# Query-weight staging regrouped into eight two-block buffers, one per head, with the expert ring given six early slots

A Trainium2 kernel in raw Bass, reviewed for correctness before it was run.

## The reference

~~~python
import math
import jax, jax.numpy as jnp
from jax import lax
import numpy as np
D_MODEL = 2048
BATCH = 1
SEQ = 256
DEPTH = 1
DEC_BATCH = 8
DEC_SEQ = 1
PAST_LEN = 2048
PAGE_SIZE = 128
GLA_HEADS = 4
GLA_DK = (D_MODEL // 2) // GLA_HEADS
GLA_DV = D_MODEL // GLA_HEADS
GLA_RANK = 16
GLA_TAU = 16
GLA_CHUNK = 64
CONV_DIM = D_MODEL
CONV_WIDTH = 3
PEER_HEADS = 8
N_KEYS = 128
N_EXPERTS = N_KEYS * N_KEYS
PEER_TOPK = 16
DQ_HALF = 128
PEER_BLOCK = 128
EPS = 1e-6
W_IN_WIDTHS = (GLA_HEADS * GLA_DK, GLA_HEADS * GLA_DK, GLA_HEADS * GLA_DV, GLA_HEADS * GLA_DV,
               GLA_RANK, CONV_DIM, CONV_DIM, CONV_DIM, D_MODEL, D_MODEL)
D_IN = sum(W_IN_WIDTHS)
kernel_name = "gla_shortconv_peer_hybrid_step"
def rmsnorm(x, g):
    xf = x.astype(jnp.float32)
    xf = xf * lax.rsqrt(jnp.mean(xf * xf, axis=-1, keepdims=True) + EPS)
    return (xf * g.astype(jnp.float32)).astype(x.dtype)
def gla_chunked(q, k, v, loga, s0):
    B, L, H, DK = q.shape
    DV = v.shape[-1]
    C = math.gcd(L, GLA_CHUNK)
    n = L // C
    def to_chunks(t):
        return t.astype(jnp.float32).reshape(B, n, C, H, t.shape[-1]).transpose(1, 0, 3, 2, 4)
    qs, ks, vs, gs = to_chunks(q), to_chunks(k), to_chunks(v), to_chunks(loga)
    causal = jnp.tril(jnp.ones((C, C), dtype=bool))
    def step(S, inp):
        qc, kc, vc, gc = inp
        b = jnp.cumsum(gc, axis=2)
        diff = b[:, :, :, None, :] - b[:, :, None, :, :]
        decay = jnp.exp(jnp.where(causal[None, None, :, :, None], diff, -jnp.inf))
        attn = jnp.einsum('bhid,bhjd,bhijd->bhij', qc, kc, decay)
        o = (jnp.einsum('bhij,bhjv->bhiv', attn, vc)
             + jnp.einsum('bhid,bhdv->bhiv', qc * jnp.exp(b), S))
        bl = b[:, :, -1:, :]
        S_new = (jnp.exp(bl[:, :, 0, :])[..., None] * S
                 + jnp.einsum('bhjd,bhjv->bhdv', kc * jnp.exp(bl - b), vc))
        return S_new, o
    S_fin, o = lax.scan(step, s0.astype(jnp.float32), (qs, ks, vs, gs))
    o = o.transpose(1, 0, 3, 2, 4).reshape(B, L, H, DV)
    return o.astype(q.dtype), S_fin.astype(s0.dtype)
def peer(h, w_query, sub_keys, expert_u, expert_v):
    B, L, D = h.shape
    T = B * L
    ht = h.reshape(T, D)
    q = (ht @ w_query).reshape(T, PEER_HEADS, 2, DQ_HALF)
    s1 = jnp.einsum('thd,nd->thn', q[:, :, 0], sub_keys[0]).astype(jnp.float32)
    s2 = jnp.einsum('thd,nd->thn', q[:, :, 1], sub_keys[1]).astype(jnp.float32)
    v1, i1 = lax.top_k(s1, PEER_TOPK)
    v2, i2 = lax.top_k(s2, PEER_TOPK)
    cand = (v1[..., :, None] + v2[..., None, :]).reshape(T, PEER_HEADS, PEER_TOPK * PEER_TOPK)
    cidx = (i1[..., :, None] * N_KEYS + i2[..., None, :]).reshape(T, PEER_HEADS, PEER_TOPK * PEER_TOPK)
    top, pos = lax.top_k(cand, PEER_TOPK)
    idx = jnp.take_along_axis(cidx, pos, axis=-1)
    g = jax.nn.softmax(top, axis=-1).astype(h.dtype)
    blk = math.gcd(T, PEER_BLOCK)
    nb = T // blk
    def one_block(args):
        xb, ib, gb = args
        u = jnp.take(expert_u, ib, axis=0)
        a = jnp.einsum('thkd,td->thk', u, xb)
        w = gb * jax.nn.gelu(a, approximate=False)
        vg = jnp.take(expert_v, ib, axis=0)
        return jnp.einsum('thk,thkd->td', w, vg)
    out = lax.map(one_block, (ht.reshape(nb, blk, D),
                              idx.reshape(nb, blk, PEER_HEADS, PEER_TOPK),
                              g.reshape(nb, blk, PEER_HEADS, PEER_TOPK)))
    return out.reshape(B, L, D)
def layer(x, s_gla, s_conv, norm1_g, w_in, w_alpha_up, b_alpha, gla_norm_g, conv_w, conv_b,
          w_out, norm2_g, w_query, sub_keys, expert_u, expert_v):
    B, L, _ = x.shape
    h = rmsnorm(x, norm1_g)
    p = h @ w_in
    points = []
    acc = 0
    for w in W_IN_WIDTHS[:-1]:
        acc += w
        points.append(acc)
    q, k, v, r, alr, cb, cc, cx, ga, gb = jnp.split(p, points, axis=-1)
    loga = jax.nn.log_sigmoid((alr @ w_alpha_up + b_alpha).astype(jnp.float32)) / GLA_TAU
    q = q.reshape(B, L, GLA_HEADS, GLA_DK) * (GLA_DK ** -0.5)
    k = k.reshape(B, L, GLA_HEADS, GLA_DK)
    v = v.reshape(B, L, GLA_HEADS, GLA_DV)
    loga = loga.reshape(B, L, GLA_HEADS, GLA_DK)
    o, s_gla_new = gla_chunked(q, k, v, loga, s_gla)
    o = rmsnorm(o, gla_norm_g.reshape(GLA_HEADS, GLA_DV))
    y_a = jax.nn.silu(r) * o.reshape(B, L, GLA_HEADS * GLA_DV)
    u = cc * cx
    buf = jnp.concatenate([s_conv.astype(u.dtype), u], axis=1)
    z = conv_b
    for j in range(CONV_WIDTH):
        z = z + buf[:, j:j + L] * conv_w[j]
    y_b = cb * z
    s_conv_new = buf[:, L:]
    m = jax.nn.sigmoid(ga) * y_a + jax.nn.sigmoid(gb) * y_b
    x = x + m @ w_out
    x = x + peer(rmsnorm(x, norm2_g), w_query, sub_keys, expert_u, expert_v)
    return x, s_gla_new, s_conv_new.astype(s_conv.dtype)
def setup_inputs(seed: int = 0) -> dict:
    key = jax.random.key(seed)
    ks = jax.random.split(key, 20)
    nrm = jax.random.normal
    f32 = jnp.float32
    return {
        "x_prompt": nrm(ks[0], (BATCH, SEQ, D_MODEL), f32),
        "x_sample": nrm(ks[1], (DEC_BATCH, DEC_SEQ, D_MODEL), f32),
        "state_gla": 0.5 * nrm(ks[2], (DEPTH, DEC_BATCH, GLA_HEADS, GLA_DK, GLA_DV), f32),
        "state_conv": nrm(ks[3], (DEPTH, DEC_BATCH, CONV_WIDTH - 1, CONV_DIM), f32),
        "norm1_g": 1.0 + 0.02 * nrm(ks[4], (DEPTH, D_MODEL), f32),
        "w_in": nrm(ks[5], (DEPTH, D_MODEL, D_IN), f32) * D_MODEL ** -0.5,
        "w_alpha_up": nrm(ks[6], (DEPTH, GLA_RANK, GLA_HEADS * GLA_DK), f32) * GLA_RANK ** -0.5,
        "b_alpha": 1.0 + 0.1 * nrm(ks[7], (DEPTH, GLA_HEADS * GLA_DK), f32),
        "gla_norm_g": 1.0 + 0.02 * nrm(ks[8], (DEPTH, GLA_HEADS * GLA_DV), f32),
        "conv_w": nrm(ks[9], (DEPTH, CONV_WIDTH, CONV_DIM), f32) * CONV_WIDTH ** -0.5,
        "conv_b": 0.02 * nrm(ks[10], (DEPTH, CONV_DIM), f32),
        "w_out": nrm(ks[11], (DEPTH, D_MODEL, D_MODEL), f32) * D_MODEL ** -0.5,
        "norm2_g": 1.0 + 0.02 * nrm(ks[12], (DEPTH, D_MODEL), f32),
        "w_query": nrm(ks[13], (DEPTH, D_MODEL, PEER_HEADS * 2 * DQ_HALF), f32) * D_MODEL ** -0.5,
        "sub_keys": nrm(ks[14], (DEPTH, 2, N_KEYS, DQ_HALF), f32) * DQ_HALF ** -0.5,
        "expert_u": nrm(ks[15], (DEPTH, N_EXPERTS, D_MODEL), f32) * D_MODEL ** -0.5,
        "expert_v": 0.1 * nrm(ks[16], (DEPTH, N_EXPERTS, D_MODEL), f32),
        "norm_f_g": 1.0 + 0.02 * nrm(ks[17], (D_MODEL,), f32),
    }
def reference(x_prompt, x_sample, state_gla, state_conv, norm1_g, w_in, w_alpha_up, b_alpha,
              gla_norm_g, conv_w, conv_b, w_out, norm2_g, w_query, sub_keys, expert_u, expert_v,
              norm_f_g):
    xp, xs = x_prompt, x_sample
    zero_gla = jnp.zeros((BATCH, GLA_HEADS, GLA_DK, GLA_DV), state_gla.dtype)
    zero_conv = jnp.zeros((BATCH, CONV_WIDTH - 1, CONV_DIM), state_conv.dtype)
    gla_p, conv_p, gla_s, conv_s = [], [], [], []
    for l in range(DEPTH):
        wts = (norm1_g[l], w_in[l], w_alpha_up[l], b_alpha[l], gla_norm_g[l], conv_w[l], conv_b[l],
               w_out[l], norm2_g[l], w_query[l], sub_keys[l], expert_u[l], expert_v[l])
        xp, sg, sc = layer(xp, zero_gla, zero_conv, *wts)
        gla_p.append(sg)
        conv_p.append(sc)
        xs, sg, sc = layer(xs, state_gla[l], state_conv[l], *wts)
        gla_s.append(sg)
        conv_s.append(sc)
    y_prompt = rmsnorm(xp, norm_f_g)
    y_sample = rmsnorm(xs, norm_f_g)
    return (y_prompt, y_sample, jnp.stack(gla_p), jnp.stack(conv_p), jnp.stack(gla_s), jnp.stack(conv_s))
_drawn_inputs = setup_inputs
def setup_inputs(seed=0):
    import zlib
    import numpy as np
    out = dict(_drawn_inputs(seed))
    spreads = {}
    factors = {'gla_norm_g': 8.0, 'conv_b': 5.646, 'norm2_g': 8.0, 'norm_f_g': 2.823}
    for name, (base, spread) in spreads.items():
        noise = np.random.default_rng([zlib.crc32(name.encode()), seed]).standard_normal(out[name].shape)
        drawn = base * np.exp(spread * noise) if base else spread * noise
        out[name] = __import__('jax').numpy.asarray(drawn.astype(out[name].dtype))
    for name, factor in factors.items():
        out[name] = (out[name] * factor).astype(out[name].dtype)
    return out
~~~

## The kernel before

This version passed the check below.

Parts that the change does not touch are left out, as marked.

~~~python
from contextlib import ExitStack
import concourse.bass as bass
from concourse import mybir
F32 = mybir.dt.float32
F32R = mybir.dt.float32r
U32 = mybir.dt.uint32
ALU = mybir.AluOpType
ACT = mybir.ActivationFunctionType
AX_X = mybir.AxisListType.X
P = 128
EPS = 1e-6
CHUNK = 128
TAU = 16.0
ONE = 1
NEG_BIG = -3.0e38
def hybrid_step(nc, x_prompt, x_sample, state_gla, state_conv, norm1_g, w_in, w_alpha_up, b_alpha,
                gla_norm_g, conv_w, conv_b, w_out, norm2_g, w_query, sub_keys, expert_u, expert_v,
                norm_f_g, y_prompt, y_sample, gla_prompt, conv_prompt, gla_sample, conv_sample):
    D = x_prompt.shape[2]
    TP, TS = x_prompt.shape[1], x_sample.shape[0]
    T = TP + TS
    KT = D // P
    H, DK, DV = state_gla.shape[2:]
    KD = DK // P
    HV = DV // P
    RANK = w_alpha_up.shape[1]
    NKEY = sub_keys.shape[2]
    PH, TOPK = 8, 16
    assert T == 2 * P + TS and KD == 2 and HV == 4 and TS * TOPK == P and NKEY == P
    COL_K = H * DK
    COL_V = 2 * H * DK
    COL_R = COL_V + H * DV
    COL_ALR = COL_R + H * DV
    COL_CB = COL_ALR + RANK
    COL_CC, COL_CX, COL_GA, COL_GB = (COL_CB + D * j for j in (1, 2, 3, 4))
    SIX = (COL_R, COL_GA, COL_CB, COL_CC, COL_CX, COL_GB)
    B_Q, B_K, B_V, B_SIX = 1, 1 + H * KD, 1 + 2 * H * KD, 1 + 2 * H * KD + KT
    SIX_PER_HEAD = 2 * 6 * 2
    B_OUT = B_SIX + H * SIX_PER_HEAD
    B_QRY = B_OUT + KT
    B_END = B_QRY + 2 * PH
    N_PAR = 5 * H + 3
    N_CONSTS, N_LATE_CONSTS = 22, 12
    N_LINKS = 17
    POSTS = 2 * 4 * 2
# ... lines 46 to 60 left out
    with ExitStack() as ctx:
        top = (nc.sbuf_base + 63) // 64 * 64
        where = [top]
        def sb_at(name, shape, dt, at):
            return nc.alloc_sbuf_tensor_at(name, shape, dt, offset=at)
        def room(nbytes):
# ... lines 67 to 69 left out
            return at
        def size(shape):
            n = 4
            for s in shape[1:]:
# ... lines 74 to 77 left out
        def sem(name):
            return ctx.enter_context(nc.semaphore(name))
# ... lines 80 to 108 left out
        v_tok = sb_at("v_tok", [P, 3, D], F32, at_tok)
        x2_tok = sb_at("x2_tok", [P, 3, D], F32, at_tok)
        at_head = where[0]
        v_h = sb("v_h", [P, 2, DV])
        q_h = sb("q_h", [P, KD, T])
        k_h = sb("k_h", [P, KD, T])
        la_h = sb("la_h", [P, KD, T])
        la_tmp = sb_at("la_tmp", [P, H * KD, T], F32, at_head)
        cols = sb("cols", [P, H * KD, 8])
        cols_h = sb("cols_h", [P, KD, 8])
# ... lines 119 to 129 left out
        S = sb("S", [P, KD, DV])
# ... lines 131 to 133 left out
        at_ring = room(4 * 4 * DV)
        s_ring = [sb_at(f"s_ring{s}", [P, DV], F32, at_ring + 4 * s * DV) for s in range(4)]
        sq_junk = sb_at("sq_junk", [P, D], F32, at_ring)
        q_sel = sb("q_sel", [P, KD, TS, TS])
        v_row = [sb(f"v_row{s}", [P, DV]) for s in range(2)]
# ... lines 139 to 145 left out
        u_rows = sb("u_rows", [P, HV * P])
        wau = sb_at("wau", [P, H * DK], F32, at_gate)
        prow = sb_at("prow", [P, P], F32, at_head)
        krow = sb_at("krow", [P, 2, P], F32, at_head + 512)
        crow = sb_at("crow", [P, D], F32, at_head + 2048)
        alr = sb_at("alr", [P, T], F32, at_gate + size([P, HV, T]))
        stage = [sb_at(f"stage{s}", [P, T], F32, at_head + 1056 * s) for s in range(2)]
        bank = [ctx.enter_context(nc.psum_tensor(f"bank{b}", [P, 512], F32)) for b in range(8)]
        ACC, MISC, OB, KV0, KV1, OS = 0, 2, 3, 4, 5, 6
        xn_tok = sb_at("xn_tok", [P, 3, D], F32, at_qk)
        x2_junk = sb_at("x2_junk", [P, D], F32, at_act)
        assert at_qk + size([P, 3, D]) + size([P, P]) <= at_tok
        where[0] = at_head + 2112
        h2T = sb("h2T", [P, KT, T])
        at_h2T = at_head + 2112
        spread = sb("spread", [P, P])
        same_j = sb_at("same_j", [P, P], F32, at_qk + size([P, 3, D]))
        q_s = sb("q_s", [P, 2, PH, TS])
        sc = sb("sc", [P, 2, PH, 2, NKEY])
# ... lines 165 to 173 left out
        key_sel = sb("key_sel", [P, 2, TOPK])
        soft = sb("soft", [P, TOPK])
        soft_s = sb("soft_s", [P, 1])
        soft_r = sb("soft_r", [P, 1])
        rstd_hj = sb("rstd_hj", [P, 2])
        pick_j = sb("pick_j", [P, PH, TS])
        picks = sb("picks", [P, 2, TOPK])
        wide = sb("wide", [P, 2, PH, TOPK])
        own = sb("own", [P, 2, PH, TOPK])
        own_s = sb("own_s", [P, 2, PH])
        N_BLK = 2 * PH
        idx_all = sb("idx_all", [P, N_BLK * TOPK], U32)
        g_all = sb("g_all", [P, N_BLK * TOPK])
        w_all = sb("w_all", [P, N_BLK * TOPK])
        idx_s = sb("idx_s", [P, PH], U32)
        g_s = sb("g_s", [P, PH])
        w_s = sb("w_s", [P, PH])
        N_DIAG = 8
        diag = [sb(f"diag{s}", [P, P]) for s in range(N_DIAG)]
        diag_s = [sb(f"diag_s{s}", [P, TS]) for s in range(PH)]
        RING = 8
        ring_at = [at_act + s * size([P, D]) for s in range(4)] + [at_w + s * size([P, D]) for s in range(4)]
        ring = [sb_at(f"ring{s}", [P, D], F32, at) for s, at in enumerate(ring_at)]
        g_row = sb("g_row", [P, D])
        wslot = [sb_at(f"wslot{s}", [P, KT, P], F32, at_w + s * size([P, D])) for s in range(4)]
        xslot = [sb_at(f"xslot{s}", [P, KT, P], F32, at_qk + s * size([P, D])) for s in range(3)]
        xs_rep = sb_at("xs_rep", [P, D], F32, at_h2T)
        gf_row = sb_at("gf_row", [P, D], F32, at_h2T + size([P, D]))
        y_tok = x2_tok
        S_U, S_V = 10, 12
        ROWS = 3
        QUERIES = {1: (5, 6), 2: (7,)}
        def on_pe(g, s):
            return s % 2 == 0 if g < N_BLK - 1 else s % 3 == 0 and s < 15
        ORDER = (0, 2, 1)
        def sum_bank(t):
            return 0 if t == 1 else 4
        U_, V_, US_, VS_ = "u", "v", "us", "vs"
        turn_of, done_at = {}, {}
        n_by = {"dot": 0, "dve": 0, "pe": 0}
        order_of = []
        for g in range(N_BLK + 1):
            for s in range(TOPK):
                if g < N_BLK:
                    order_of.append((U_, g, s, "dot"))
                if g > 0:
                    order_of.append((V_, g - 1, s, "pe" if on_pe(g - 1, s) else "dve"))
                if g == S_U and s % 2:
                    order_of.append((US_, 0, s // 2, "dot"))
                if g == S_V and s % 2:
                    order_of.append((VS_, 0, s // 2, "pe"))
        for n, (kind, g, s, who) in enumerate(order_of):
            n_by[who] += 1
            turn_of[kind, g, s] = n
            done_at[n] = (who, n_by[who])
        diag_free = [done_at[n][1] for n, (kind, _, _, who) in enumerate(order_of) if kind == V_ and who == "pe"]
        SMALL, FEW = 16, 4
        slot_of = [n % FEW if n < SMALL else n % RING for n in range(len(order_of))]
        before = [max((z for z in range(max(n - 2 * RING, 0), n) if slot_of[z] == slot_of[n]), default=None)
                  for n in range(len(order_of))]
        nth_in_slot = [slot_of[:n].count(slot_of[n]) for n in range(len(order_of))]
        def ring_slot(kind, g, s):
            return slot_of[turn_of[kind, g, s]]
        def landed(kind, g, s):
            return 16 * (nth_in_slot[turn_of[kind, g, s]] + 1)
        def eaten(kind, g, s):
            return done_at[turn_of[kind, g, s]][1]
        v_dram = nc.dram_tensor("v_samples", [TS, D], F32, kind="Internal").ap()
        consts = sem("consts")
        x_in = [sem(f"x_in{t}") for t in range(3)]
        par_in = sem("par_in")
        conv_in = sem("conv_in")
        keys_in = sem("keys_in")
        wau_in = sem("wau_in")
        par_T = sem("par_T")
        par_ready = sem("par_ready")
        raw_in = [sem(f"raw_in{s}") for s in range(4)]
        hi_done = sem("hi_done")
        lo_done = sem("lo_done")
        mm_done = sem("mm_done")
        acc_read = sem("acc_read")
        post_done = sem("post_done")
# ... lines 256 to 295 left out
        u_read = sem("u_read")
        u_out = sem("u_out")
        chain = sem("chain")
        m_ready = sem("m_ready")
        granted = sem("granted")
        conv_copy = sem("conv_copy")
        x2_in = sem("x2_in")
        cleared = sem("cleared")
        soft_in = sem("soft_in")
        soft_e = sem("soft_e")
        spread_mm = sem("spread_mm")
        retrieved = sem("retrieved")
        row_in = sem("row_in")
        h2_ready = sem("h2_ready")
        rep_mm = sem("rep_mm")
        rep_ready = sem("rep_ready")
        ring_in = [sem(f"ring_in{s}") for s in range(RING)]
        u_used = sem("u_used")
        pe_used = sem("pe_used")
        dve_used = sem("dve_used")
        q_s_ready = sem("q_s_ready")
        xslot_in = [sem(f"xslot_in{s}") for s in range(3)]
        wslot_in = [sem(f"wslot_in{s}") for s in range(4)]
        h2_turned = sem("h2_turned")
        h2T_ready = sem("h2T_ready")
        sc_mm = sem("sc_mm")
        sc_ready = sem("sc_ready")
        rstd_ready = sem("rstd_ready")
        pick_ready = sem("pick_ready")
        wide_ready = sem("wide_ready")
        s_scores = sem("s_scores")
        s_picked = sem("s_picked")
        gelu_done = sem("gelu_done")
        w_ready = sem("w_ready")
        ws_gelu = sem("ws_gelu")
        ws_ready = sem("ws_ready")
        diag_ready = sem("diag_ready")
        diag_s_ready = sem("diag_s_ready")
        sum_ready = sem("sum_ready")
        y_sum = sem("y_sum")
        y_ss = sem("y_ss")
        y_mean = sem("y_mean")
        y_root = sem("y_root")
        y_rstd = sem("y_rstd")
        y_ready = sem("y_ready")
        y_out = sem("y_out")
        from_one = (head_done, post_done, decayed, o_mm, o_tr, u_out, os_mm, attn_mm,
                    kv_ready, S_out, o_ready, acc_read, k_read, attn_ready, s_new, oT_ready, u_read)
        block = ctx.enter_context(nc.Block())
        def m_at(k):
            return k // 4 * 2 + k % 4 // 2 * (KT // 2) + k % 2
        def kv_at(m):
            return kv_even if m % KD == 0 else v_row[m // KD % 2]
        def raw_slot(n0):
            return n0 % 4, n0 // 4 + 1
        def raw_loads(n0, i, L):
            return 16 * raw_slot(n0)[1] + i * (16 * (L // 4))
        Q_SLOTS = ("x0", "x1", "x2", "r1", "r2", "r3", "r0", "w0", "w1", "w2", "w3", "x1", "x2", "r1", "r2", "r3")
        Q_NTH = [Q_SLOTS[:j].count(Q_SLOTS[j]) for j in range(2 * PH)]
        Q_LAST = [max((z for z in range(j) if Q_SLOTS[z] == Q_SLOTS[j]), default=None) for j in range(2 * PH)]
        def last_raw(s):
            return B_QRY - 1 - (B_QRY - 1 - s) % 4
        def q_buf(j):
            s = int(Q_SLOTS[j][1])
            return {"r": raw, "x": xslot, "w": wslot}[Q_SLOTS[j][0]][s]
        def q_landed(j):
            s = int(Q_SLOTS[j][1])
            if Q_SLOTS[j][0] == "r":
                return raw_in[s], 16 * (last_raw(s) // 4 + Q_NTH[j] + 2)
            return {"x": xslot_in, "w": wslot_in}[Q_SLOTS[j][0]][s], 16 * (Q_NTH[j] + 1)
        @block.sync
        def _(sp):
            for counter in from_one:
                sp.sem_inc(counter, ONE)
            for t in range(2):
                sp.dma_start(x_tok[:, t, :], x_p[:, t, :]).then_inc(x_in[t], 16)
            sp.dma_start(x_tok[0:TS, 2, :], x_s).then_inc(x_in[2], 16)
            n_par = 0
            for h in range(H):
                r = 20 * h
                span = slice(h * DV, (h + 1) * DV)
                for src in (gla_norm_g[:, span], conv_w[0, 0:1, span], conv_w[0, 1:2, span],
                            conv_w[0, 2:3, span], conv_b[:, span]):
                    sp.dma_start(prow[r:r + HV, :], src.rearrange("o (r c) -> (o r) c", c=P)).then_inc(par_in, 16)
                    r += HV
                    n_par += 1
            for r, src in ((80, norm1_g), (80 + KT, norm2_g), (80 + 2 * KT, b_alpha)):
                rows = src.shape[1] // P
                sp.dma_start(prow[r:r + rows, :], src.rearrange("o (r c) -> (o r) c", c=P)).then_inc(par_in, 16)
                n_par += 1
            assert n_par == N_PAR
            sp.dma_start(crow[0:2 * TS, :], state_conv.rearrange("o j s d -> (o j s) d")).then_inc(conv_in, 16)
            sp.dma_start(krow[:], sub_keys.rearrange("o s n d -> n (o s) d")).then_inc(keys_in, 16)
            sp.dma_start(wau[0:RANK, :], w_alpha_up.rearrange("o r n -> (o r) n")).then_inc(wau_in, 16)
            sp.dma_start(conv_sample.rearrange("o j s d -> (o j) s d")[:, 0, :],
                         state_conv.rearrange("o j s d -> (o j) s d")[:, 1, :]).then_inc(conv_copy, 16)
            def load(n0, src, i=0, L=0):
                s = raw_slot(n0)[0]
                if n0 >= 4:
                    sp.wait_ge(lo_done, n0 - 3 + i * L)
                sp.dma_start(raw[s][:], src).then_inc(raw_in[s], 16)
            load(0, win[:, :, COL_ALR:COL_ALR + P])
            for n in (1, 2, 3):
                load(n, win[:, :, (n - 1) * P:n * P])
            with sp.Fori(0, 7) as i:
                for j in range(4):
                    load(4 + j, win[:, :, bass.ds((3 + j) * P + i * (4 * P), P)], i, 4)
            load(B_SIX - 1, win[:, :, (B_SIX - 2) * P:(B_SIX - 1) * P])
            with sp.Fori(0, H) as i:
                for b in range(SIX_PER_HEAD):
                    cg, t, half = b // 12, (b // 2) % 6, b % 2
                    load(B_SIX + b, win[:, :, bass.ds(SIX[t] + (2 * cg + half) * P + i * DV, P)], i, 24)
            with sp.Fori(0, 4) as i:
                for j in range(4):
                    load(B_OUT + j, wout[:, :, bass.ds(j * P + i * (4 * P), P)], i, 4)
            sp.wait_ge(cleared, 1)
            sp.wait_ge(x2_in, 32)
            sp.dma_start(g_row[:], norm2_g.partition_broadcast(P).rearrange("p o d -> p (o d)")).then_inc(row_in, 16)
            sp.wait_ge(al_done, 2 * KT)
            for j in range(2 * PH):
                s = int(Q_SLOTS[j][1])
                if Q_LAST[j] is not None:
                    sp.wait_ge(mm_done, B_QRY + Q_LAST[j] + 1)
                elif Q_SLOTS[j][0] == "r":
                    sp.wait_ge(lo_done, last_raw(s) + 1)
                elif Q_SLOTS[j][0] == "w":
                    sp.wait_ge(mm_done, B_QRY)
                sp.dma_start(q_buf(j)[:], wqry[:, :, j * P:(j + 1) * P]).then_inc(q_landed(j)[0], 16)
            sp.wait_ge(mm_done, B_END)
            sp.dma_start(gf_row[:], norm_f_g.partition_broadcast(P)).then_inc(row_in, 16)
            for nth, t in enumerate(ORDER):
                sp.wait_ge(y_ready, nth + 1)
                out, src = ((y_prompt.rearrange("b (t p) d -> p (b t) d", p=P)[:, t, :], y_tok[:, t, :]) if t < 2
                            else (y_sample.rearrange("b s d -> (b s) d"), y_tok[0:TS, 2, :]))
                sp.dma_start(out, src).then_inc(y_out, 16)
            sp.wait_ge(conv_copy, 16)
            sp.wait_ge(y_out, 48)
        @block.gpsimd
        def _(pool):
            g = nc.gpsimd
            n = 0
            def made(ins):
                nonlocal n
                n += 1
                ins.then_inc(consts, 1)
            def ones_where(out, pattern, base, mult, first=None):
                made(g.memset(out, 0.0))
                pool.wait_ge(consts, n)
                made(g.affine_select(out=out, in_=out, compare_op=ALU.not_equal, fill=1.0, base=base,
# ... lines 445 to 479 left out
            with pool.Fori(0, H) as i:
# ... lines 481 to 495 left out
                M = KD * TS
# ... lines 497 to 515 left out
                for s in range(4):
                    pool.wait_ge(s_out[s], i * (4 * 16) + 64)
                    pool.sem_inc(granted, 1)
            for s in range(4):
                pool.wait_ge(s_out[s], H * 64)
            pool.wait_ge(head_done, ONE + H)
            g.dma_start(x2_tok[:, 0:2, :], x_p).then_inc(x2_in, 16)
            g.dma_start(x2_tok[0:TS, 2, :], x_s).then_inc(x2_in, 16)
            pool.wait_ge(cleared, 1)
            sample_rows(spread, 1, -TOPK, P)
            made(g.memset(same_j[:], 0.0))
            for h in range(PH):
                pool.wait_ge(consts, n)
                made(g.affine_select(out=same_j[:].rearrange("p (j r) -> p j r", j=TS),
                                     in_=same_j[:].rearrange("p (j r) -> p j r", j=TS),
                                     compare_op=ALU.not_equal, fill=1.0, base=-TS * h,
                                     pattern=[[-1, TS], [0, TOPK]], channel_multiplier=1))
            assert n == N_CONSTS + N_LATE_CONSTS, n
            def free_slot(n):
                if before[n] is None:
                    if slot_of[n] >= FEW:
                        pool.wait_ge(mm_done, B_QRY + Q_SLOTS.index(f"w{slot_of[n] - FEW}") + 1)
                else:
                    who, count = done_at[before[n]]
                    if who == "dot":
                        pool.wait_ge(u_used, count)
                    elif who == "dve":
                        pool.wait_ge(dve_used, count)
                    else:
                        pool.wait_ge(pe_used, count)
            def fetch(table, kind, g_, s, idx):
                n = turn_of[kind, g_, s]
                free_slot(n)
                g.indirect_dma_start(ring[slot_of[n]][:], None, table,
                                     bass.IndirectOffsetOnAxis(ap=idx, axis=0)).then_inc(ring_in[slot_of[n]], 16)
            for b in range(N_BLK + 1):
                if b < N_BLK:
                    pool.wait_ge(retrieved, b + 1)
                if b == S_U:
                    pool.wait_ge(s_picked, 1)
                for s in range(TOPK):
                    if b < N_BLK:
                        fetch(eu, U_, b, s, idx_all[:, b * TOPK + s:b * TOPK + s + 1])
# ... lines 559 to 565 left out
        def _(act):
            a = nc.scalar
            def hi(n0, i=0, L=0):
                s = raw_slot(n0)[0]
                act.wait_ge(raw_in[s], raw_loads(n0, i, L))
                a.activation(w_hi[n0 % 2][:], raw[s][:], ACT.Copy).then_inc(hi_done, 1)
            def evac_wait(n0, i, L):
                act.wait_ge(post_done, ONE + posts(n0 - 4) + i * (POSTS if L == 24 else L if n0 >= B_V else 0))
# ... lines 574 to 599 left out
            hi(1)
            act.wait_ge(mm_done, 1)
            hi(2)
            a.activation(alr[0:RANK, :], bank[ACC][0:RANK, 0:T], ACT.Copy).then_inc(acc_read, 1)
            def log_decay(step):
                if step == 0:
# ... lines 606 to 613 left out
            def qkv_block(n0, i, L, out):
                act.wait_ge(mm_done, n0 + 1 + i * L)
                if n0 + 2 < B_QRY:
                    hi(n0 + 2, i, L)
                evac_wait(n0, i, L)
                a.activation(out, bank[ACC + n0 % 2][:, 0:T], ACT.Copy).then_inc(acc_read, 1)
            for b in range(4):
                qkv_block(B_Q + b, 0, 0, qk[:, b, :])
# ... lines 622 to 666 left out
            with act.Fori(0, H) as i:
                for b in range(SIX_PER_HEAD):
                    n0 = B_SIX + b
                    cg, t, half = b // 12, (b // 2) % 6, b % 2
                    src = bank[ACC + n0 % 2][:, 0:T]
                    act.wait_ge(mm_done, n0 + 1 + i * 24)
                    hi(n0 + 2, i, 24)
                    evac_wait(n0, i, 24)
# ... lines 675 to 726 left out
                act.dma_start(stp_out[:, bass.ds(i, 1), :, :].rearrange("p o k v -> p (o k) v"), S[:]).then_inc(S_out, 16)
            act.wait_ge(mm_done, B_OUT)
            for k in range(0, KT, 2):
                act.wait_ge(m_ready, 2 * (k // (KT // H) + 1))
# ... lines 731 to 748 left out
            h2_part(KT - 1)
            act.wait_ge(post_done, ONE + posts(B_QRY - 1))
            squares(3, 0)
            squares(4, 1)
# ... lines 753 to 755 left out
            def query_out(n0):
                half, h = (n0 - B_QRY) % 2, (n0 - B_QRY) // 2
                act.wait_ge(mm_done, n0 + 1)
                src = bank[ACC + n0 % 2]
                a.activation(q_s[:, half, h, :], src[:, TP:T], ACT.Copy).then_inc(q_s_ready, 1)
                a.activation(stage[n0 % 2][:, 0:TP], src[:, 0:TP], ACT.Copy).then_inc(acc_read, 1)
            def scores_out(n0):
                half, h = (n0 - B_QRY) % 2, (n0 - B_QRY) // 2
                act.wait_ge(sc_mm, n0 - B_QRY + 1)
                a.activation(sc[:, :, h, half, :], bank[MISC + n0 % 2][:, 0:2 * P].rearrange("p (t c) -> p t c", t=2),
                             ACT.Copy).then_inc(sc_ready, 1)
# ... lines 767 to 834 left out
        def _(dve):
            v = nc.vector
            count = [0]
            def lo(n0, i=0, L=0):
                s = raw_slot(n0)[0]
                dve.wait_ge(hi_done, n0 + 1 + i * L)
                v.tensor_tensor(w_lo[n0 % 2][:], raw[s][:], w_hi[n0 % 2][:].bitcast(F32),
                                ALU.subtract).then_inc(lo_done, 1)
            def norm(p, src, out):
                dve.wait_ge(ss_done, 3 * p + 3)
# ... lines 845 to 869 left out
            for m in range(H * KD):
                dve.wait_ge(la_mm, m + 1)
                v.tensor_scalar(la[:, m, :], bank[2 + m % 6][:, 0:T],
                                pcol[:, 80 + 2 * KT + m:81 + 2 * KT + m], None, ALU.add).then_inc(la_ev, 1)
            for b in range(3):
                lo(B_Q + b + 2)
# ... lines 876 to 891 left out
            v.tensor_scalar(cols[:, :, 2:4], mid, 1.0 / TAU, None, ALU.mult)
            v.tensor_scalar(cols[:, :, 4:6], last, 1.0 / TAU, None, ALU.mult).then_inc(la_step, 1)
            dve.wait_ge(la_step, 5)
            dve.sem_inc(la_ready, 1)
# ... lines 896 to 908 left out
            def head_step(i, b, link):
# ... lines 910 to 981 left out
                M = KD * TS
# ... lines 983 to 1015 left out
            def x_add(n0, i, L):
                if n0 == B_OUT:
                    dve.wait_ge(x2_in, 32)
                dve.wait_ge(v_tr, KT + n0 - B_OUT + 1 + i * L)
                col = slice((n0 - B_OUT) * P, (n0 - B_OUT + 1) * P)
                src = bank[MISC + n0 % 2]
# ... lines 1022 to 1094 left out
            def experts_of(b):
# ... lines 1096 to 1099 left out
                soft_norm(b if b < 9 else b + 1, every)
                v.tensor_scalar(g_all[:, blk], soft[:], soft_r[:], None, ALU.mult).then_inc(retrieved, 1)
            def dot(b, s):
                k = ring_slot(U_, b, s)
# ... lines 1104 to 1129 left out
            def y_add(t):
                q, nth = P if t < 2 else TS, ORDER.index(t)
                dve.wait_ge(sum_ready, nth + 1)
                if t < 2:
                    dve.wait_ge(dve_used, max(eaten(V_, t * PH + PH - 1, s) for s in range(TOPK) if not on_pe(t * PH + PH - 1, s)))
                for j in range(4):
                    part = y_tok[0:q, t, j * 512:(j + 1) * 512]
# ... lines 1137 to 1151 left out
            R = PH * TS
# ... lines 1153 to 1181 left out
            dve.wait_ge(row_in, 16)
            dve.wait_ge(mm_done, B_QRY + 1)
            row_tile(0)
            keys_of(0)
# ... lines 1186 to 1188 left out
            for b in range(N_BLK + 1):
                for s in range(TOPK):
# ... lines 1191 to 1216 left out
                    if b == ROWS and s in (9, 12):
                        if s == 9:
                            dve.wait_ge(mm_done, B_END)
                        row_tile(1 if s == 9 else 2)
                    if b == 7 and s in (9, 11, 13):
# ... lines 1222 to 1236 left out
        def _(pe):
            mm = nc.tensor.matmul
            tr = nc.tensor.transpose
            def turn(p, src):
                for k in range(KT):
# ... lines 1242 to 1244 left out
                    for t in range(3):
                        q = P if t < 2 else TS
                        if k == 0 and t in (0, 2):
                            if p == 0 or t == 2:
                                pe.wait_ge(xn_done, 3 + p)
                            else:
                                pe.wait_ge(post_done, ONE + posts(B_QRY - 1))
                        ins = tr(b[:, t * P:t * P + q], src[t][0:q, t, k * P:(k + 1) * P], ident[0:q, 0:q])
                    ins.then_inc(tr_done, 1)
            def project(n0, i=0, L=0, parts_from=None):
                pe.wait_ge(lo_done, n0 + 1 + i * L)
                if n0:
                    pe.wait_ge(acc_read, ONE + n0 - 1 + i * L)
                out = bank[ACC + n0 % 2][:, 0:T]
                for k in range(KT):
# ... lines 1260 to 1264 left out
                    ins = mm(out, lo_, act_hi[:, k, :], start=False, stop=(k == KT - 1))
                ins.then_inc(mm_done, 1)
            def to_tokens(n0, i=0, L=0):
                pe.wait_ge(acc_read, ONE + n0 + 1 + i * L)
# ... lines 1269 to 1271 left out
                for t in range(2):
                    tr(b[:, t * P:(t + 1) * P], st[:, t * P:(t + 1) * P], ident[:])
                mm(b[0:TS, 2 * P:3 * P], st[:, TP:T], ident[:], start=True, stop=True).then_inc(v_tr, 1)
            pe.wait_ge(consts, N_CONSTS)
            pe.wait_ge(par_in, 16 * N_PAR)
# ... lines 1277 to 1282 left out
            R = 2 * TS
# ... lines 1284 to 1312 left out
            def head_step(i, b):
                M = KD * TS
                project(B_SIX + b, i, 24)
                for c in (0, 1):
                    if b == 8 * c + 3:
# ... lines 1318 to 1320 left out
                        for k in range(KD):
                            mm(bank[MISC][:, 0:P], dk[:, k, :], dq[:, k, :], start=(k == 0), stop=(k == KD - 1))
                        for k in range(KD):
                            ins = tr(bank[MISC][:, (1 + k) * P:(2 + k) * P], dk1[:, k, :], ident[:])
                        ins.then_inc(attn_mm, 1)
                    if b == 8 * c + 5:
# ... lines 1327 to 1334 left out
                        pe.wait_ge(u_read, ONE + i * 4 + 2 * c)
                        mm(bank[OB][:], attn[:], v_h[:, c, :], start=True, stop=(c == 0))
                        if c:
                            for k in range(KD):
                                mm(bank[OB][:], dq0[:, k, :], S[:, k, :], start=False, stop=(k == KD - 1))
                        for k in range(KD):
                            ins = mm(bank[KV0 + k][:], k_tok[:, k, :], v_h[:, c, :], start=True, stop=True)
                        ins.then_inc(o_mm, 1)
                for c, at in ((0, 9), (1, 17), (2, 23)):
                    if b == at:
                        pe.wait_ge(o_ready, ONE + i * 3 + c + 1)
                        if c < 2:
# ... lines 1347 to 1354 left out
                if 0 <= m < M:
# ... lines 1356 to 1358 left out
                    pe.wait_ge(s_new, ONE + i * M + m + 1)
                    mm(bank[OS][0:TS, :], q_sel[:, m % KD, m // KD, :], s_ring[m % 4][:], start=(m == 0),
                       stop=(m == M - 1)).then_inc(os_mm, 1)
                if (b // 2) % 6 == 5:
# ... lines 1363 to 1365 left out
                    pe.wait_ge(oT_ready, ONE + i * 3 + (1 if q < 2 else 2))
                    mm(bank[KV1][0:2 + TS, 0:P], u_pad[b % 2][:, TP:2 + T], ident[:],
                       start=True, stop=True).then_inc(u_tr, 1)
            with pe.Fori(0, H) as i:
                for b in range(SIX_PER_HEAD):
                    head_step(i, b)
            project(B_OUT, parts_from=KT)
            def turn_h2(k):
                pe.wait_ge(post_done, ONE + posts(B_OUT + k))
                if k >= 4:
                    pe.wait_ge(h2T_ready, k - 3)
                b = bank[4 + k % 4]
                for t in range(3):
                    q = P if t < 2 else TS
                    ins = tr(b[:, t * P:t * P + q], x2_tok[0:q, t, k * P:(k + 1) * P], ident[0:q, 0:q])
                ins.then_inc(h2_turned, 1)
            for b in range(1, KT):
                project(B_OUT + b)
                to_tokens(B_OUT + b - 1)
                if b >= 2:
                    turn_h2(b - 2)
            def query(n0, ks):
                j = n0 - B_QRY
                if 0 in ks:
                    landed_, count = q_landed(j)
                    pe.wait_ge(landed_, count)
                    pe.wait_ge(acc_read, ONE + n0 - 1)
                out, w = bank[ACC + n0 % 2][:, 0:T], q_buf(j)
                for k in ks:
                    if j == 0:
                        pe.wait_ge(h2T_ready, k + 1)
                    ins = mm(out, w[:, k, :], h2T[:, k, :], start=(k == 0), stop=(k == KT - 1))
                if KT - 1 in ks:
                    ins.then_inc(mm_done, 1)
            def scores(n0):
                j = n0 - B_QRY
                pe.wait_ge(acc_read, ONE + n0 + 1)
                if j >= 2:
                    pe.wait_ge(sc_ready, j - 1)
                else:
                    pe.wait_ge(post_done, ONE + posts(n0 - 2))
                b, st = bank[MISC + n0 % 2], stage[n0 % 2]
                for t in range(2):
                    ins = mm(b[:, t * P:(t + 1) * P], st[:, t * P:(t + 1) * P], keysT[:, j % 2, :], start=True, stop=True)
                ins.then_inc(sc_mm, 1)
            def weigh(b, s, nth, first, final):
                k, t = ring_slot(V_, b, s), b // PH
                pe.wait_ge(diag_ready, nth + 1)
                pe.wait_ge(ring_in[k], landed(V_, b, s))
                for j in range(4):
                    ins = mm(bank[sum_bank(t) + j][:], diag[nth % N_DIAG][:], ring[k][:, j * 512:(j + 1) * 512],
                             start=first, stop=final)
                ins.then_inc(pe_used, 1)
            def weigh_s(s):
# ... lines 1420 to 1424 left out
                for j in range(4):
                    ins = mm(bank[sum_bank(2) + j][0:TS, :], diag_s[s][:], ring[k][:, j * 512:(j + 1) * 512],
                             start=(s == 0), stop=(s == PH - 1))
                ins.then_inc(pe_used, 1)
            every_k = range(KT)
            query(B_QRY, range(0, 6))
            to_tokens(B_QRY - 1)
            turn_h2(KT - 2)
            query(B_QRY, range(6, 12))
            turn_h2(KT - 1)
            query(B_QRY, range(12, KT))
            query(B_QRY + 1, every_k)
            scores(B_QRY)
            scores(B_QRY + 1)
            for h in range(1, 5):
                for half in range(2):
                    query(B_QRY + 2 * h + half, every_k)
                for half in range(2):
                    scores(B_QRY + 2 * h + half)
            R = PH * TS
            nth = 0
            for b in range(1, N_BLK + 1):
                for s in range(TOPK):
                    if on_pe(b - 1, s):
                        if b == PH + 1 and s == 0:
                            pe.wait_ge(s_picked, 1)
                        t0, t1 = (b - 1) % PH == 0 and s == 0, (b - 1) % PH == PH - 1
                        final = t1 and not any(on_pe(b - 1, z) for z in range(s + 1, TOPK))
                        weigh(b - 1, s, nth, t0, final)
                        nth += 1
# ... lines 1455 to 1457 left out
                    if b == S_V and s % 2:
                        weigh_s(s // 2)
                        if s // 2 == PH - 1:
                            pe.wait_ge(pe_used, eaten(VS_, 0, PH - 1))
                            pe.sem_inc(sum_ready, 1)
                    for m, h in enumerate(QUERIES.get(b, ())):
                        if s % 2 == 0 and 8 * m <= s < 8 * m + 8:
                            half, part = s % 8 // 4, s % 4 // 2
                            query(B_QRY + 2 * h + half, range(8 * part, 8 * part + 8))
                            if s % 8 == 6:
                                for half in range(2):
                                    scores(B_QRY + 2 * h + half)
                    if b == 6 and s == 4:
                        pe.wait_ge(h2_ready, 3)
# ... lines 1472 to 1474 left out
                        for j in range(4):
                            mm(bank[j][:], spread[0:TS, :], xn_tok[0:TS, 2, j * 512:(j + 1) * 512],
                               start=True, stop=True).then_inc(rep_mm, 1)
                    if b == 6 and s == 14:
# ... lines 1479 to 1492 left out
_INS = ["x_prompt", "x_sample", "state_gla", "state_conv", "norm1_g", "w_in", "w_alpha_up", "b_alpha",
        "gla_norm_g", "conv_w", "conv_b", "w_out", "norm2_g", "w_query", "sub_keys", "expert_u", "expert_v",
        "norm_f_g"]
def kernel(**inputs):
# ... lines 1497 to 1501 left out
    for name in _INS:
        x = np.ascontiguousarray(inputs[name])
        arrays[f"in_{name}"] = x
        args.append(nc.dram_tensor(f"in_{name}", x.shape, mybir.dt.from_np(x.dtype), kind="ExternalInput").ap())
    xp, xs, sg, sc = (inputs[n].shape for n in _INS[:4])
    outs = [xp, xs, (sg[0], xp[0], *sg[2:]), (sc[0], xp[0], *sc[2:]), sg, sc]
    for n, shape in enumerate(outs):
        args.append(nc.dram_tensor(f"out_{n}", tuple(shape), F32, kind="ExternalOutput").ap())
# ... lines 1510 to 1513 left out
~~~

## The change

The query projection weights are now fetched one head at a time, as 256 columns in a single 16 KiB-per-partition DMA, instead of as sixteen separate 128-column blocks. The eight buffers `wq[h]` are laid over regions that are free by then: the old `xn_tok` space at `at_qk`, the raw ring at `at_raw`, and the lower half of `at_w`. Each buffer has its own semaphore `wq_in[h]`. The upper half of `at_w` is released early, so the expert gather ring starts with six slots rather than four.

~~~diff
--- before.py
+++ after.py
@@ -191,13 +191,14 @@
         N_DIAG = 8
         diag = [sb(f"diag{s}", [P, P]) for s in range(N_DIAG)]
         diag_s = [sb(f"diag_s{s}", [P, TS]) for s in range(PH)]
         RING = 8
-        ring_at = [at_act + s * size([P, D]) for s in range(4)] + [at_w + s * size([P, D]) for s in range(4)]
+        ring_at = [at_act + s * size([P, D]) for s in range(4)] + [at_w + s * size([P, D]) for s in (2, 3, 0, 1)]
         ring = [sb_at(f"ring{s}", [P, D], F32, at) for s, at in enumerate(ring_at)]
         g_row = sb("g_row", [P, D])
-        wslot = [sb_at(f"wslot{s}", [P, KT, P], F32, at_w + s * size([P, D])) for s in range(4)]
-        xslot = [sb_at(f"xslot{s}", [P, KT, P], F32, at_qk + s * size([P, D])) for s in range(3)]
+        two = 2 * size([P, D])
+        wq_at = (at_qk, at_raw + two, at_raw, at_qk + size([P, D]), at_w, at_raw + two, at_raw, at_qk + size([P, D]))
+        wq = [sb_at(f"wq{h}", [P, KT, 2 * P], F32, at) for h, at in enumerate(wq_at)]
         xs_rep = sb_at("xs_rep", [P, D], F32, at_h2T)
         gf_row = sb_at("gf_row", [P, D], F32, at_h2T + size([P, D]))
         y_tok = x2_tok
         S_U, S_V = 10, 12
@@ -226,10 +227,10 @@
             n_by[who] += 1
             turn_of[kind, g, s] = n
             done_at[n] = (who, n_by[who])
         diag_free = [done_at[n][1] for n, (kind, _, _, who) in enumerate(order_of) if kind == V_ and who == "pe"]
-        SMALL, FEW = 16, 4
-        slot_of = [n % FEW if n < SMALL else n % RING for n in range(len(order_of))]
+        FEW = 6
+        slot_of = [n % FEW if n < 3 * FEW else (n - 3 * FEW) % RING for n in range(len(order_of))]
         before = [max((z for z in range(max(n - 2 * RING, 0), n) if slot_of[z] == slot_of[n]), default=None)
                   for n in range(len(order_of))]
         nth_in_slot = [slot_of[:n].count(slot_of[n]) for n in range(len(order_of))]
         def ring_slot(kind, g, s):
@@ -313,10 +314,9 @@
         u_used = sem("u_used")
         pe_used = sem("pe_used")
         dve_used = sem("dve_used")
         q_s_ready = sem("q_s_ready")
-        xslot_in = [sem(f"xslot_in{s}") for s in range(3)]
-        wslot_in = [sem(f"wslot_in{s}") for s in range(4)]
+        wq_in = [sem(f"wq_in{h}") for h in range(PH)]
         h2_turned = sem("h2_turned")
         h2T_ready = sem("h2T_ready")
         sc_mm = sem("sc_mm")
         sc_ready = sem("sc_ready")
@@ -349,21 +349,8 @@
         def raw_slot(n0):
             return n0 % 4, n0 // 4 + 1
         def raw_loads(n0, i, L):
             return 16 * raw_slot(n0)[1] + i * (16 * (L // 4))
-        Q_SLOTS = ("x0", "x1", "x2", "r1", "r2", "r3", "r0", "w0", "w1", "w2", "w3", "x1", "x2", "r1", "r2", "r3")
-        Q_NTH = [Q_SLOTS[:j].count(Q_SLOTS[j]) for j in range(2 * PH)]
-        Q_LAST = [max((z for z in range(j) if Q_SLOTS[z] == Q_SLOTS[j]), default=None) for j in range(2 * PH)]
-        def last_raw(s):
-            return B_QRY - 1 - (B_QRY - 1 - s) % 4
-        def q_buf(j):
-            s = int(Q_SLOTS[j][1])
-            return {"r": raw, "x": xslot, "w": wslot}[Q_SLOTS[j][0]][s]
-        def q_landed(j):
-            s = int(Q_SLOTS[j][1])
-            if Q_SLOTS[j][0] == "r":
-                return raw_in[s], 16 * (last_raw(s) // 4 + Q_NTH[j] + 2)
-            return {"x": xslot_in, "w": wslot_in}[Q_SLOTS[j][0]][s], 16 * (Q_NTH[j] + 1)
         @block.sync
         def _(sp):
             for counter in from_one:
                 sp.sem_inc(counter, ONE)
@@ -411,17 +398,23 @@
             sp.wait_ge(cleared, 1)
             sp.wait_ge(x2_in, 32)
             sp.dma_start(g_row[:], norm2_g.partition_broadcast(P).rearrange("p o d -> p (o d)")).then_inc(row_in, 16)
             sp.wait_ge(al_done, 2 * KT)
-            for j in range(2 * PH):
-                s = int(Q_SLOTS[j][1])
-                if Q_LAST[j] is not None:
-                    sp.wait_ge(mm_done, B_QRY + Q_LAST[j] + 1)
-                elif Q_SLOTS[j][0] == "r":
-                    sp.wait_ge(lo_done, last_raw(s) + 1)
-                elif Q_SLOTS[j][0] == "w":
-                    sp.wait_ge(mm_done, B_QRY)
-                sp.dma_start(q_buf(j)[:], wqry[:, :, j * P:(j + 1) * P]).then_inc(q_landed(j)[0], 16)
+            sp.wait_ge(mm_done, B_OUT + 1)
+            def load_query(h):
+                sp.dma_start(wq[h][:], wqry[:, :, 2 * h * P:2 * (h + 1) * P]).then_inc(wq_in[h], 16)
+            load_query(0)
+            sp.wait_ge(lo_done, B_QRY - 1)
+            load_query(1)
+            sp.wait_ge(lo_done, B_QRY)
+            load_query(2)
+            sp.wait_ge(mm_done, B_QRY)
+            load_query(4)
+            sp.wait_ge(mm_done, B_QRY + 2)
+            load_query(3)
+            for h in (5, 6, 7):
+                sp.wait_ge(mm_done, B_QRY + 2 * (h - 4) + 2)
+                load_query(h)
             sp.wait_ge(mm_done, B_END)
             sp.dma_start(gf_row[:], norm_f_g.partition_broadcast(P)).then_inc(row_in, 16)
             for nth, t in enumerate(ORDER):
                 sp.wait_ge(y_ready, nth + 1)
@@ -533,9 +526,9 @@
             assert n == N_CONSTS + N_LATE_CONSTS, n
             def free_slot(n):
                 if before[n] is None:
                     if slot_of[n] >= FEW:
-                        pool.wait_ge(mm_done, B_QRY + Q_SLOTS.index(f"w{slot_of[n] - FEW}") + 1)
+                        pool.wait_ge(mm_done, B_QRY + 10)
                 else:
                     who, count = done_at[before[n]]
                     if who == "dot":
                         pool.wait_ge(u_used, count)
@@ -1386,16 +1379,15 @@
                     turn_h2(b - 2)
             def query(n0, ks):
                 j = n0 - B_QRY
                 if 0 in ks:
-                    landed_, count = q_landed(j)
-                    pe.wait_ge(landed_, count)
+                    pe.wait_ge(wq_in[j // 2], 16)
                     pe.wait_ge(acc_read, ONE + n0 - 1)
-                out, w = bank[ACC + n0 % 2][:, 0:T], q_buf(j)
+                out, w, cols_ = bank[ACC + n0 % 2][:, 0:T], wq[j // 2], slice(j % 2 * P, (j % 2 + 1) * P)
                 for k in ks:
                     if j == 0:
                         pe.wait_ge(h2T_ready, k + 1)
-                    ins = mm(out, w[:, k, :], h2T[:, k, :], start=(k == 0), stop=(k == KT - 1))
+                    ins = mm(out, w[:, k, cols_], h2T[:, k, :], start=(k == 0), stop=(k == KT - 1))
                 if KT - 1 in ks:
                     ins.then_inc(mm_done, 1)
             def scores(n0):
                 j = n0 - B_QRY
~~~

## The check

The check is the build for the chip, then a run in the instruction-level simulator with its race detector on. The run must end, and the outputs must be finite and agree with the reference within bounds. The ways it can end:

A. it passes
B. a data race: two accesses to the same memory (SBUF, PSUM or DRAM) that nothing orders, a PSUM bank conflict among them
C. a semaphore race: a wait that different increments can meet, or an increment or clear that is not ordered with a wait and can change what the wait sees
D. deadlock or hang: instructions wait on each other for ever, whether the build finds the cycle, the simulator stops, or the run times out
E. NaN or inf turns up in an output or on the way
F. wrong values: finite, but they differ from the reference by more than the check allows
G. a read of memory that was never written or still holds another tile's data, or an access out of bounds
H. the build refuses the kernel: no space, an operand or instruction that the hardware rules do not allow, or a check of the builder such as low-precision accumulation
I. the chip stops the program with an error

## The review, before the run

Sizes: `size([P, D])` is 8192 bytes per partition, so each `wq[h]` covers 16384. One `k` row of `[P, KT, 2 * P]` is 1024 bytes. The even query reads its first 512 bytes and the odd query the other 512. Both queries of a head therefore read across the whole buffer.

**`at_qk`, least trusted.** `wq[0]` covers bytes 0..16383 from `at_qk`. `xn_tok` is `[P, 3, D]` at the same address, so `xn_tok[:, 0, :]` is bytes 0..8191, which is `wq[0]` for k = 0..7.
- `row_tile` is not shown. The later matmul on `xn_tok[0:TS, 2, ...]` behind `pe.wait_ge(h2_ready, 3)` indicates that it writes `xn_tok[:, t, :]`.
- DVE guards the first call with `dve.wait_ge(mm_done, B_QRY + 1)` and then `row_tile(0)`. The diff leaves this line alone.
- `mm_done` reaches n0 + 1 when block n0 ends, so the wait covers query j = 0 only.
- Before the change that was exact: `x0` was the sole tenant of those 8 KiB and only j = 0 used it.
- Now `query(B_QRY + 1, every_k)` reads bytes k*1024+512..k*1024+1023 for k = 0..7 of the same range. It follows j = 0 directly on PE, and its `mm_done` value is B_QRY + 2.
- No visible wait orders DVE's write after these eight matmul reads. `row_in` comes from an SP load, and the squares for the norm depend on `post_done`, not on query 1. The overview page of the Trainium skill says engines synchronise only through semaphores.
- The wait needed is B_QRY + 2. An accidental order could exist only if the hidden ACT code evacuated query 1 before its part in the rstd that `row_tile(0)` uses. The retained wait suggests otherwise.

**Other tenants of `at_qk`.**
- `wq[3]` (bytes 8192..24575) loads after `mm_done` B_QRY + 2, when head 0 is finished. Safe.
- `wq[7]` loads after B_QRY + 8, when head 3 is finished. Safe.
- `row_tile(1)` and `row_tile(2)` wait for B_END. Safe.
- `same_j` starts at byte 24576, outside every `wq`.
- `wq[0]`'s load keeps the `cleared` and `al_done` waits and adds `mm_done` B_OUT + 1.

**`at_raw`.** B_SIX = 33, B_OUT = 129, B_QRY = 145. The last blocks in raw slots 2 and 3 are 142 and 143, and `lo_done` >= 144 covers both. Slots 1 and 0 end with 141 and 144, and `lo_done` >= 145 covers both. `lo` waits for `hi_done`, so ACT's reads are covered too. `wq[5]` waits for B_QRY + 4 (head 1 done) and `wq[6]` for B_QRY + 6 (head 2 done). Safe.

**`at_w` and the ring.** `wq[4]` takes the first two 8 KiB slots after `mm_done` B_QRY, when the projections are done.
- Ring slots 6 and 7 are those same bytes. Their first uses, n = 24 and 25, wait for B_QRY + 10, when j = 8 and 9 are done.
- Ring slots 4 and 5 lie in the upper half. Their first fetch sits behind `retrieved` >= 1, which depends on scores issued after all projections.
- At the schedule change, n = 18 follows 12 in slot 0, n = 22 follows 16 and n = 23 follows 17. All lie inside the 16-entry look-back.

**Counts and progress.** Each `wq_in[h]` receives one DMA of 16 and PE waits for 16. SP's waits name only earlier queries, and heads 0 to 4 run before the expert loop, so no cycle appears. `landed` still follows `nth_in_slot`.

**Values and build.** Load columns 2hP..2(h+1)P and the slice `j % 2 * P` select the same block j as before. Dtypes and matmul shapes are unchanged. The semaphore count rises by one. No stale use of the removed names is visible.

The expected first report is a PE read of `wq[0]` against a DVE write of `xn_tok[:, 0, :]`. Wrong scores for head 0's second half would be the consequence if it ran on.

Chances: A 9, B 80, C 2, D 2, E 1, F 3, G 1, H 2, I 0.
Forecast: B.

## The result

The version failed with a data race.

~~~text
RaceCondition: Single-core race (core 0)
WRITE(xn_tok_125) without proper synchronization with prior op READ(wq0_183) which is PE instruction #7388, but this WRITE is only synchronized with PE instructions through #7387.
Prior Instruction I-10532 :  PE Matmult wait:S[acc_read]>=146 out=[dt.float32@bank0_set:[[512, 128], [1, 264]]] in=[dt.float32@h2T_127_set:[[4224, 128], [1, 264]], dt.float32@wq0_183_set+128:[[4096, 128], [1, 128]]] start_tensor_calc=True stop_tensor_calc=False tile_size=(128, 128) tile_position=(0, 0) 
Current Instruction I-5131 : DVE TensorScalarPtr wait:S[mm_done]>=146 out=[dt.float32@xn_tok_125_set:[[6144, 128], [1, 2048]]] in=[dt.float32@x2_tok_77_set:[[6144, 128], [1, 2048]], dt.float32@rstd_61_set:[[3, 128], [1, 1]], dt.float32@g_row_182_set:[[2048, 128], [1, 2048]]] op0=AluOpType.mult reverse0=False op1=AluOpType.mult reverse1=False apply_transpose=False is_tensor_scalar_addr=False is_scalar_tensor_tensor=True is_tensor_tensor_scan=False negate_second_output=False  update:S[h2_ready]++1
~~~

## The repair

A later version passed the same check. Against the failing version:

~~~diff
--- before.py
+++ after.py
@@ -1167,23 +1167,23 @@
                 for m in range(2):
                     ins = v.tensor_tensor(own[:, m], bank[1][:, m * P:(m + 1) * P].rearrange("p (h k) -> p h k", h=PH),
                                           own16[:].unsqueeze(1).broadcast_to([P, PH, TOPK]), ALU.mult)
                 chained(ins)
                 chained(v.tensor_reduce(own_s[:], own[:], AX_X, ALU.add))
                 v.tensor_copy(idx_s[:], own_s[:, 0])
                 v.tensor_copy(g_s[:], own_s[:, 1]).then_inc(s_picked, 1)
             v.tensor_copy(pick_j[0:TS], ident[0:TS, 0:TS].unsqueeze(1).broadcast_to([TS, PH, TS])).then_inc(pick_ready, 1)
             dve.wait_ge(row_in, 16)
-            dve.wait_ge(mm_done, B_QRY + 1)
-            row_tile(0)
             keys_of(0)
             pairs_of(0)
             experts_of(0)
+            dve.wait_ge(mm_done, B_QRY + 2)
+            row_tile(0)
             dve.wait_ge(h2_ready, 1)
             for b in range(N_BLK + 1):
                 for s in range(TOPK):
                     if b < N_BLK:
                         dot(b, s)
                     if b > 0:
                         if s == 0:
                             weights_of(b - 1)
                             if b == S_U + 1:
~~~

## Which parts matter

Each of these was run through the same check:

- only the part of the repair at lines 1176 to 1177 (from `dve.wait_ge(mm_done, B_QRY + 1)`) of the failing version: deadlocked ("DeadlockException: Deadlock detected! / simulate(): machine quiescent with 17 timeline(s) still parked — deadlock: /   core 0 I-1026: parked on SemWait { wait: SyncWait { sync_type: semaphore, id: 190, ant_name: Some("u_used"), wait_mode: sem_ge_imm, wait_value: Some(1), wait_reg: None }, receive_overhead_ns: 8 }")
- only the part of the repair at lines 1181 to 1181 (from `dve.wait_ge(h2_ready, 1)`) of the failing version: failed with a data race, as before

## Why

**The fault.** The change put a wider buffer on memory whose guard was still counted for the old layout. `wq_at` begins with `at_qk`, and `xn_tok = sb_at("xn_tok", [P, 3, D], F32, at_qk)` starts at the same address. Before the change, the first 8 KiB per partition there held `xslot[0]`, which `Q_SLOTS` gave to query j = 0 alone. Now `wq[0]`, of shape `[P, KT, 2 * P]`, serves j = 0 and j = 1, and each `k` row interleaves their columns.

DVE still runs `dve.wait_ge(mm_done, B_QRY + 1)` and then `row_tile(0)`. With B_QRY = 1 + 16 + 16 + 96 + 16 = 145, that wait is for 146, as the message prints. `mm_done` reaches 146 when query j = 0 ends. DVE may then write while j = 1 is still reading.

**The message.** The PE read is `wq0_183_set+128` with 128 columns and `start_tensor_calc=True`. That is k = 0 of an odd block, since `cols_` for j = 1 is 128..255. Its wait, `acc_read` >= 146, is `ONE + n0 - 1` for n0 = 146, so this is `query(B_QRY + 1, every_k)`. The output is bank 0, as n0 % 2 = 0 requires.

The write covers 2048 elements from the start of `xn_tok`, which is `xn_tok[:, 0, :]`. Elements 128..255 lie inside it. "Only synchronized with PE instructions through #7387" fits the last matmul of query j = 0, the one that carries the increment of `mm_done`. By layout k = 1..7 are exposed too; the tool names only k = 0.

**The repair.** It removes the early wait and `row_tile(0)`, and places `dve.wait_ge(mm_done, B_QRY + 2)` and `row_tile(0)` after `experts_of(0)`. The value 147 comes from the last matmul of query j = 1, the last reader of `wq[0]`. This is a real order between reader and writer, so it cures the fault.

**The partial runs.** They separate the two halves.
- Adding only the late pair leaves the early `row_tile(0)` behind 146, and the race stays.
- Deleting only the early pair leaves no `row_tile(0)` before `dve.wait_ge(h2_ready, 1)`. In DVE order that wait stands before the loop whose first `dot(0, 0)` would give `u_used` its first count. The message shows `row_tile` itself updating `h2_ready`, and in the printed code tiles 1 and 2 are called inside that loop, so DVE appears to park on a count it should have made itself. In Pool order, fetches n = 0..5 fill the six slots, and n = 6 returns to slot 0 with `pool.wait_ge(u_used, count)`, count 1. Pool therefore waits for DVE, and DVE waits for an increment that, as printed, now stands behind its own wait. Only the `u_used` waiter is printed; DVE's place is inferred from the code.

So the early call must not stay behind 146, and a call behind a sufficient wait must exist.

**What is not settled.** Changing `B_QRY + 1` to `B_QRY + 2` in place looks like the smallest repair: query j = 1 waits for `wq_in[0]` and `acc_read` >= 146, and no visible line makes either depend on DVE's later work. Not run. Moving the call while keeping 146 was not run either. `keys_of(0)` may already wait for the scores of both halves, which PE issues after query j = 1, but its body is left out. The move past `experts_of(0)` may be scheduling alone; no run isolates it.

The ring changes, `FEW = 6`, the loads on SP and the semaphores `wq_in` are untouched by the repair.

## On a chip

Yes, it can do harm: once query j = 0 ends, nothing holds DVE's write back until PE has finished query j = 1, so normalised activations can replace weights that query j = 1 has yet to read, giving wrong head 0 scores with nothing in the printed code to detect it. Whether a given run is hit depends on timing that was not measured. This rests on the code and on the Trainium skill's "Trainium Architecture — The Big Picture", which says engines run in parallel, synchronise only through semaphores, and that unsynchronised access to the same memory is a real hazard.

## The review in hindsight

The review named the fault, the letter and the pair of accesses. The deciding step was to list every tenant of `at_qk` and ask which query is the last reader of the bytes `row_tile(0)` writes. It then compared that reader's `mm_done` value, B_QRY + 2, with the value in the unchanged line `dve.wait_ge(mm_done, B_QRY + 1)`.

Two supporting steps made this firm. It worked out that a `k` row of `wq[0]` interleaves both blocks, so query j = 1 reads inside the first 8 KiB as well. It also noted that the old wait was exact because `x0` had served j = 0 alone. The body of `row_tile` was left out, and its write to `xn_tok[:, t, :]` was inferred from the later matmul; the message confirms it.

The value it called for, B_QRY + 2, is the one in the repair. The places it closed, namely the raw ring, the `at_w` slots and the jump from six to eight ring slots, are neither named by the message nor changed by the repair. No real flaw shows.

## What to carry to other kernels

When buffers are merged or widened, list again every other tenant of the same bytes and find the new last reader. Then recompute every wait that guards an overwrite, including waits in engines the change does not edit. A count that was exact for one block per buffer can be short when the buffer serves two; here it was short by one. If an instruction that also raises a semaphore is moved, delete and re-insert it together, since here the deletion alone deadlocked.
